# A change to a kernel

A Trainium2 kernel in raw Bass. Each change is traced through the code before it is run; then its result is given, and at the end why.

## The inputs

From the reference program:

~~~python
D_MODEL = 1024
BATCH = 1
SEQ = 512
DEPTH = 2
GRID_W = 64
CTX_LEN = 256
HEAD_DIM = 64
N_GROUPS = 4
MIX_WIDTH = D_MODEL
GROUP_WIDTH = MIX_WIDTH // N_GROUPS
GROUP_HEADS = GROUP_WIDTH // HEAD_DIM
Q_BLOCK = 128
ROPE_THETA = 10000.0
NORM_EPS = 1e-6
NEG_INF = -1e30
GQA_KV_HEADS = 2
MLA_Q_RANK = D_MODEL // 4
MLA_KV_RANK = D_MODEL // 8
MLA_NOPE_DIM = 64
MLA_ROPE_DIM = 32
MLA_V_DIM = GROUP_WIDTH // GROUP_HEADS
RWKV_DECAY_LORA = 64
RWKV_ICLR_LORA = 64
RWKV_GATE_LORA = 160
RWKV_GN_EPS = 64e-5
SWA_KV_HEADS = 2
WINDOW = 128
D_FF = 4 * D_MODEL
A_COLS = GROUP_WIDTH + 2 * GQA_KV_HEADS * HEAD_DIM
B_COLS = MLA_Q_RANK + MLA_KV_RANK + MLA_ROPE_DIM
C_COLS = 3 * GROUP_WIDTH + RWKV_DECAY_LORA + RWKV_ICLR_LORA + RWKV_GATE_LORA
D_COLS = GROUP_WIDTH + 2 * SWA_KV_HEADS * HEAD_DIM
IN_COLS = A_COLS + B_COLS + C_COLS + D_COLS
IN_CUTS = (A_COLS, A_COLS + B_COLS, A_COLS + B_COLS + C_COLS)
kernel_name = 'hybrid_parallel_group_flow_block'
~~~

The reference program's inputs, by name, type and shape:

~~~text
x: float32 [1, 512, 1024]
c: float32 [1, 1024]
ctx: float32 [1, 256, 1024]
c_ctx: float32 [1024]
w_mod: float32 [2, 1024, 6144]
b_mod: float32 [2, 6144]
g_pre_mix: float32 [2, 1024]
g_post_mix: float32 [2, 1024]
g_pre_mlp: float32 [2, 1024]
g_post_mlp: float32 [2, 1024]
w_in: float32 [2, 1024, 2496]
gqa_q_norm: float32 [2, 64]
gqa_k_norm: float32 [2, 64]
mla_q_norm: float32 [2, 256]
mla_kv_norm: float32 [2, 128]
mla_w_uq: float32 [2, 256, 384]
mla_w_ukv: float32 [2, 128, 512]
rwkv_mu: float32 [2, 1056]
rwkv_w0: float32 [2, 2, 256]
rwkv_w2: float32 [2, 2, 64, 256]
rwkv_a0: float32 [2, 2, 256]
rwkv_a2: float32 [2, 2, 64, 256]
rwkv_k_k: float32 [2, 2, 256]
rwkv_k_a: float32 [2, 2, 256]
rwkv_r_k: float32 [2, 4, 64]
rwkv_g2: float32 [2, 160, 256]
rwkv_ln_w: float32 [2, 256]
rwkv_ln_b: float32 [2, 256]
swa_sink: float32 [2, 4]
w_out: float32 [2, 1024, 1024]
w_mlp1: float32 [2, 1024, 4096]
w_mlp2: float32 [2, 4096, 1024]
~~~

## The kernel

This version passes the check below. Parts that the changes do not touch are left out, as marked.

~~~python
from contextlib import ExitStack
import concourse.bass as bass
from concourse import mybir
import numpy as np
ALU = mybir.AluOpType
ACT = mybir.ActivationFunctionType
AX = mybir.AxisListType
F32 = mybir.dt.float32
BF16 = mybir.dt.bfloat16
F32R = mybir.dt.float32r
ds = bass.ds
P = 128
DM = 1024
# ... lines 14 to 17 left out
NBL, NBC = LAT // P, CTX // P
NB = NBL + NBC
# ... lines 20 to 41 left out
DECAY = 0.6065306597126334
CH = 64
LEVELS = (2, 4, 8, 16, 32)
FAR = 1e30
A_Q, A_K, A_V, D_Q, D_K, D_V, C_Q, C_KV = 0, 2, 3, 4, 6, 7, 8, 10
R_R, R_K, R_V, R_WA, R_GL, R_MISC = 11, 13, 15, 17, 18, 19
LAST = DEPTH - 1
OUT_ORDER = (0, 1, 2, 3, 6, 7, 4, 5)
# ... lines 50 to 52 left out
PC = {}
_at = 0
for _name, _n in (("b_mod", 48), ("g_pre_mix", 8), ("g_post_mix", 8), ("g_pre_mlp", 8), ("g_post_mlp", 8),
                  ("q_norm", 1), ("k_norm", 1), ("cq_norm", 2), ("ckv_norm", 1), ("mu", 9), ("w0", 4), ("a0", 4),
                  ("k_k", 4), ("k_a", 4), ("r_k", 2), ("sink", 4)):
    PC[_name] = _at
    _at += _n
NPC = _at
# ... lines 61 to 67 stand in the diff
W_P, W_PT, W_QT = 14336, 15872, 17408
W_KD, W_G, W_LN = 0, 3072, 17920
W_W2A2, W_G2A, W_G2B, W_SMASK, W_SG, W_A, W_RN = 6400, 7424, 7680, 7936, 8704, 11776, 14848
W_SCAN, SCAN_HALF = 4608, 6400
ABR, AKR, AN, AV, TN, TT, ZZ, TOKS, XM = 0, 1024, 2048, 2560, 3072, 3584, 4096, 5120, 6144
RM, NS_ = TN, ABR
WORK = 18432
F_SLAB = NZ * TOK
F_WORK = F_SLAB + SLOTS * SLAB
FLAT = F_WORK + WORK
W_HI, W_LO, W_SPLIT = 0, KT * TOK, 14336
def backbone(nc, xT_d, cT_d, pcol_d, constf_d, constm_d, rope_d, wmask_d, wmod_d, win_d, wout_d, w1_d, w2_d,
             uq_d, ukv_d, w2a2_d, g2_d, ln_d, smask_d, out_d):
    with ExitStack() as ctx:
# ... lines 82 to 85 left out
        def sem(name):
            return ctx.enter_context(nc.semaphore(name))
# ... lines 88 to 93 left out
        kf = sb("kf", NKF * P)
        km = sb("km", NKM, BF16)
# ... lines 96 to 102 left out
        bon = sb("bon", NB * 4)
        dec = sb("dec", 8 * NB)
        eps = sb("eps", 1)
        ps = ctx.enter_context(nc.psum_tensor("ps", [P, 4096], F32))
# ... lines 107 to 113 left out
        halves = bd.rearrange("p (j i) -> p i j", j=2)
# ... lines 115 to 143 left out
        mix = hT[:, 4 * TOK:6 * TOK].rearrange("p (b f) -> p b f", b=NB)
# ... lines 145 to 156 left out
        pre_hi, pre_lo = (part_hi, None, part_mlp), part_h
        o_hi, o_lo = part_hi, part_h
        h1_hi, h1_lo = part_hi, part_lo
        h1 = zv[:, 2 * KT:2 * KT + 2, :]
        yT = zv[:, 0:KT, :]
        sq = zv[:, KT:2 * KT, :]
        NS, RS, SUMS = 2048, 2560, 1024
# ... lines 164 to 170 stand in the diff
        vtok = zT[:, 8 * TOK:10 * TOK].rearrange("p (b f) -> p b f", b=NB)
        bonus_in = zv[:, R_K:R_K + 2, :]
        yrev = zT[:, R_K * TOK:(R_K + 2) * TOK].rearrange("p (b f) -> p b f", b=NB)
        w2a2, g2a, g2b = wv(W_W2A2, 1024), wv(W_G2A, 256), work[0:32, W_G2B:W_G2B + 256]
        smask = wv(W_SMASK, TOK)
        sg, aa, rn = wv(W_SG, 4, TOK), wv(W_A, 4, TOK), wv(W_RN, 4, TOK)
        def cells(half, off, *dims):
            return bass.AP(flat, 64 * max(half, 0) * FLAT + off, [[FLAT, P if half < 0 else 64], *dims])
        def bank(half, off, *dims):
            return bass.AP(ps, 64 * max(half, 0) * 4096 + off, [[4096, P if half < 0 else 64], *dims])
        C1 = [1, 64]
        RV, DI = F_SLAB, F_SLAB + 6 * 512
        CHD, RING = 15 * TOK, 15 * TOK + 2048
        HALF = [F_WORK + W_SCAN + x * SCAN_HALF for x in range(2)]
        ei = wv(W_RN, 4, TOK)
        FOUR = ((0, 0), (1, 1), (0, 1), (1, 0))
# ... lines 187 to 256 left out
        s_gate = sem("s_gate")
# ... lines 258 to 266 left out
        s_bonin = sem("s_bonin")
        s_bonps = sem("s_bonps")
        s_bon = sem("s_bon")
        def pair(name):
            return [sem(f"{name}{g}") for g in range(2)]
        s_aa = sem("s_aa")
        s_cs, s_ex, s_dec = sem("s_cs"), sem("s_ex"), sem("s_dec")
        s_D, s_DI, s_ake = pair("s_D"), pair("s_DI"), pair("s_ake")
        s_ab, s_abm, s_ak, s_akm = pair("s_ab"), pair("s_abm"), pair("s_ak"), pair("s_akm")
        s_tn, s_tt = pair("s_tn"), pair("s_tt")
# ... lines 277 to 289 stand in the diff
        s_ote = sem("s_ote")
        s_otl = sem("s_otl")
        s_out = sem("s_out")
        def nblocks(l):
            return NB if l < LAST else NBL
        def heads_before(l, b):
            return 12 * (NB * l + b)
        def pairs_before(l, b):
            return 6 * (NB * l + b)
# ... lines 299 to 302 left out
        def mixed(l):
            return 1 + 6 * (NB * (l + 1) if l < LAST else NB * l + NBL)
# ... lines 305 to 309 left out
        STEPS = 3
        B_CTX, B_IN, B_OUT = slice(4, 6), slice(1, 3), slice(0, 4, 3)
        ident2 = km[:, M_ID:M_ID + 64]
        def visit(l, s):
            return STEPS * l + s
# ... lines 315 to 345 left out
        def _(sp):
# ... lines 347 to 349 left out
            sp.dma_start(kf[:, :], constf_d).then_inc(s_const, 16)
# ... lines 351 to 359 left out
            for l in range(DEPTH):
                if l == 0:
# ... lines 362 to 365 left out
                    sp.dma_start(zT[:, 0:NKM], constm_d).then_inc(s_maskraw, 16)
# ... lines 367 to 371 left out
                for x in range(2):
                    sp.wait_ge(s_R[x], 2 * visit(l, STEPS))
                for n in range(KT):
                    q = n % SLOTS
                    if n == 1:
                        sp.wait_ge(s_st, stepped(l, STEPS - 1) + 3)
# ... lines 378 to 381 left out
                with sp.Fori(0, FFG) as i:
                    for half, src in ((0, w1_d), (1, w2_d)):
                        for k in range(KT):
                            q = k % SLOTS
                            sp.wait_ge(s_used[q], 1 + i * 4 + (used[0] + 2 * half + k // SLOTS))
# ... lines 387 to 400 left out
        def _(pool):
            ch = Chain(pool, s_pool)
            for first in (s_S, s_ev, s_ev2, s_P, s_T, s_O, s_pta, s_ptd, s_on, s_h1, *s_used, *s_tile):
                pool.sem_inc(first, 1)
            def split(q, fill, tile, hi_done=None):
                src = slab[:, q * SLAB:(q + 1) * SLAB]
                if hi_done is None:
                    pool.wait_ge(s_slab[q], (fill + 1) * 16)
                    pool.wait_ge(s_tile[(q - 2) % SLOTS], tile + (2 if q >= 2 else 1))
                    pool.sem_inc(s_sawslab, 1)
# ... lines 411 to 431 left out
            for l in range(DEPTH):
# ... lines 433 to 445 left out
                for i in range(NBL):
                    pool.wait_ge(s_S, 1 + heads_before(l, i))
                    pool.tensor_copy(kwin, zv[:, D_V, i * P:i * P + 384]).then_inc(s_kw, 1)
                    pool.wait_ge(s_O, 1 + 6 * (NB * l + i))
# ... lines 450 to 460 left out
                pool.sem_inc(s_shift, 1)
# ... lines 462 to 497 left out
                for f in range(2):
                    pool.tensor_tensor(bonus_in[:, f, :], bonus_in[:, f, :], zv[:, R_R + f, :],
                                       ALU.mult).then_inc(s_bonin, 1)
# ... lines 501 to 509 left out
                for x in range(2):
                    pool.wait_ge(s_y[x], answered(l, STEPS))
# ... lines 512 to 515 left out
        def _(act):
            nc_ = nc.scalar
            def par(l, name, k=0):
                return pcol[:, l * NPC + PC[name] + k:l * NPC + PC[name] + k + 1]
# ... lines 520 to 534 left out
            def root(n, nb):
                act.wait_ge(s_ssq, n + 1)
                nc_.activation(rcol[:, 0:nb], ps[:, NS:NS + nb] if narrow(n) else rcol[:, 0:nb], ACT.Sqrt,
                               scale=1.0 / DM,
# ... lines 539 to 546 left out
            for l in range(DEPTH):
                def mod_rows(done, n, bank_at, row, col):
                    act.wait_ge(done, n)
                    nc_.activation(row[:, col * 512:(col + 1) * 512], ps[:, bank_at * 512:(bank_at + 1) * 512],
                                   ACT.Copy).then_inc(s_modrow, 1)
# ... lines 552 to 570 left out
                for n, tile in enumerate(ORDER):
# ... lines 572 to 575 left out
                    nc_.activation(zv[:, tile, 0:t], ps[:, (q % 2) * 1024:(q % 2) * 1024 + t], ACT.Copy).then_inc(s_ev, 1)
# ... lines 577 to 584 left out
                for n in range(12):
                    if n == 2:
                        act.wait_ge(s_roped, 11 * l + 6)
                        nc_.activation(kB[64:96], zv[64:96, R_MISC, :].unsqueeze(1).to_broadcast([32, 4, TOK]),
                                       ACT.Copy).then_inc(s_krc, 1)
# ... lines 590 to 608 left out
                def queries(group, off):
                    if group == 1:
                        nc_.activation(qb[0:96], qB[0:96, :, ds(off, P)], ACT.Copy, scale=96.0 ** -0.5).then_inc(s_qb, 1)
                    else:
                        q, tile, done, sign = ((qa, A_Q, s_qa, 1.0), None, (qd, D_Q, s_qd, -1.0))[group]
                        nc_.activation(q, zv[:, tile:tile + 2, ds(off, P)], ACT.Copy, scale=0.125 * sign).then_inc(done, 1)
# ... lines 615 to 625 left out
                def turned(b, h):
                    pair = pairs_before(l, b) + h // 2
                    act.wait_ge(s_T, 1 + heads_before(l, b) + h + 1)
                    if pair >= 2:
                        act.wait_ge(s_O, 1 + pair - 1)
                    w = LAT if b < NBL else P
                    nc_.activation(turned_probs[pair % 2][:, h % 2, 0:w], ps[:, 2048:2048 + w], ACT.Copy).then_inc(s_pta, 1)
                def over_sums(b, p):
                    pair = pairs_before(l, b) + p
                    act.wait_ge(s_spr, pair + 1)
                    act.wait_ge(s_on, 1 + pair)
                    nc_.activation(over_sum, ps[:, SPREAD_AT:SPREAD_AT + P], ACT.Copy).then_inc(s_spre, 1)
# ... lines 638 to 659 left out
                act.wait_ge(s_qd, NB * l + nblocks(l))
# ... lines 661 to 664 left out
                nc_.activation(zv[0:32, R_MISC, :], zv[0:32, R_MISC, :], ACT.Sigmoid).then_inc(s_gate, 1)
                for n in range(4):
                    nc_.activation(rn[:, n, :], zv[:, R_K + n % 2, :], ACT.Square, scale=par(l, "k_k", n)).then_inc(s_kkq, 1)
                mod_rows(s_used[SLOTS - 1], F_REST[l] + 4, 4, scan_rows, 0)
                for n in range(12):
                    if n == 7:
                        mod_rows(s_used[SLOTS - 1], F_REST[l] + 5, 4, scan_rows, 1)
                    if n == 2:
                        act.wait_ge(s_kks, l + 1)
                        nc_.activation(small[:, 0:48], ps[:, KS:KS + 48], ACT.Sqrt).then_inc(s_kkr, 1)
# ... lines 675 to 694 left out
                for n in range(4):
# ... lines 696 to 698 left out
                    nc_.activation(dec[:, 2 * NB * n:2 * NB * (n + 1)], src[:, end:TOK:CH], ACT.Exp,
                                   scale=-DECAY).then_inc(s_dec, 1)
                    nc_.activation(ei[:, n, :], src, ACT.Exp, scale=DECAY).then_inc(s_ex, 1)
                    act.wait_ge(s_dec, 4 * l + n + 1)
                    nc_.activation(cs[:, n, :], src, ACT.Exp, scale=-DECAY).then_inc(s_ex, 1)
                mod_rows(s_used[SLOTS - 1], F_REST[l] + 7, 4, scan_rows, 0)
                def masked_keys(s, x):
                    act.wait_ge(s_ak[x], visit(l, s) + 1)
                    nc_.activation(cells(-1, HALF[x] + AKR, [1, 1024]), ps[:, 2048 * x + 1024:2048 * x + 2048],
                                   ACT.Copy).then_inc(s_ake[x], 1)
                def outputs(s, x):
                    act.wait_ge(s_y[x], answered(l, s) + 1)
                    for g in range(2):
# ... lines 712 to 715 left out
                        nc_.activation(dst[:, 0], bank(-1, o, [64, 2], C1), ACT.Copy)
                        for c in range(2):
                            ins = nc_.activation(dst[64 * c:64 * c + 64, 1], bank(1 - c, o + 512, [64, 2], C1), ACT.Copy)
                    ins.then_inc(s_ye[x], 1)
                def group_root(sl, n):
                    act.wait_ge(s_rout, 4 * l + n)
                    var = small[:, 48:72].rearrange("p (b h) -> p b h", h=4)[:, sl]
                    nc_.activation(var, var, ACT.Sqrt).then_inc(s_rt, 1)
                def out_part(f, t):
                    if f in (4, 5):
                        act.wait_ge(s_ot, 2 * l + 2)
                        src = ps[:, 2048 + (f % 2) * 1024:2048 + (f % 2) * 1024 + t]
# ... lines 728 to 733 stand in the diff
                    n = visit(l, s)
                    if s == 0:
                        masked_keys(s, 0)
                        masked_keys(s, 1)
                    for x in range(2):
# ... lines 739 to 767 stand in the diff
                                       ACT.Copy).then_inc(s_Ne[x], 1)
                    if s == STEPS - 1 and l < LAST:
                        group_root(B_CTX, 1)
                    for x in range(2):
                        if l < LAST or s:
                            outputs(s, x)
                        if s < STEPS - 1:
                            masked_keys(s + 1, x)
                for f in OUT_ORDER[4:6]:
                    out_part(f, t)
                group_root(B_IN, 2 - l)
                group_root(B_OUT, 3 - l)
                for f in OUT_ORDER[6:8]:
                    out_part(f, t)
                t = TOK if l < DEPTH - 1 else LAT
                with act.Fori(0, KT // SLOTS) as i:
                    for q in range(SLOTS):
# ... lines 785 to 787 left out
                        nc_.activation(zT[:, ds(i * (SLOTS * TOK) + q * TOK, t)], src, ACT.Copy).then_inc(s_ev, 1)
# ... lines 789 to 795 left out
                with act.Fori(0, FFG) as i:
                    for n in range(2, 2 * KT):
# ... lines 798 to 801 left out
                        nc_.activation(whi[q % 2], slab[:, q * SLAB:(q + 1) * SLAB], ACT.Copy).then_inc(s_whi, 1)
# ... lines 803 to 809 left out
        def _(dve):
# ... lines 811 to 820 left out
            V.tensor_reduce(pick[:, :].rearrange("p (i m) -> p i m", m=2),
                            bass.AP(kf, K_ID * P, [[NKF * P, P], [0, 64], [1, 2], [32, 4]]), AX.X, ALU.add).then_inc(s_silu, 1)
# ... lines 823 to 831 left out
            def token_sums(n, t):
# ... lines 833 to 836 left out
                V.tensor_reduce(rcol[:, 0:t // P], own, AX.X, ALU.add).then_inc(s_ssq, 1)
# ... lines 838 to 884 left out
            for l in range(DEPTH):
# ... lines 886 to 890 left out
                dve.sem_inc(s_modT, 1)
# ... lines 892 to 905 left out
                if l == 0:
                    dve.wait_ge(s_maskraw, 16)
                    V.tensor_copy(km[:, :], zT[:, 0:NKM]).then_inc(s_masks, 1)
# ... lines 909 to 921 left out
                for n, (where, tile) in enumerate(ROPES):
# ... lines 923 to 935 left out
                    V.tensor_tensor(dst, x, tmp, ALU.add).then_inc(s_roped, 1)
                dve.wait_ge(s_paire, 12 * (l + 1))
                columns(2, 0, 2, COL_PREP)
                def peak(b, h):
# ... lines 940 to 943 left out
                    if h >= 8:
                        edge = wmask[:, (1, 0, 0, 2)[b]] if b < NBL else wmask[:, 0, 384:640]
                        sink = 22 + ROWS_OF[h]
                        V.tensor_tensor_reduce(out=src, in0=src, in1=edge, scale=1.0, scalar=omm[:, sink:sink + 1],
                                               op0=ALU.add, op1=ALU.min, accum_out=nm).then_inc(s_nm, 1)
                    else:
                        V.tensor_reduce(nm, src, AX.X, ALU.max, negate=True).then_inc(s_nm, 1)
                def turned(b, h):
                    pair = pairs_before(l, b) + h // 2
                    dve.wait_ge(s_T, 1 + heads_before(l, b) + h + 1)
                    if pair >= 2:
                        dve.wait_ge(s_O, 1 + pair - 1)
                    a, n_ = (P, P) if b >= NBL else (LAT, P if h >= 8 else CTX)
                    V.tensor_copy(turned_probs[pair % 2][:, h % 2, a:a + n_], ps[:, 2560:2560 + n_]).then_inc(s_ptd, 1)
                def inverse_sums(b, p):
                    sm = small[:, 16 + 2 * p:18 + 2 * p]
                    dve.wait_ge(s_P, 1 + heads_before(l, b) + 2 * p + 2)
                    if p >= 4:
                        dve.wait_ge(s_es, 4 * (NB * l + b) + 2 * p - 6)
                        ch.link(V.tensor_tensor(sm, sm, small[:, 32 + 2 * p:34 + 2 * p], ALU.add))
                    V.reciprocal(sm, sm).then_inc(s_sum, 1)
                def normed(b, p):
                    pair = pairs_before(l, b) + p
                    dve.wait_ge(s_O, 1 + pair + 1)
                    dve.wait_ge(s_spre, pair + 1)
# ... lines 969 to 1064 left out
                def variances(sl):
                    ch.link(V.tensor_reduce(by_head(spans, sl), heads(squared, PAIR_), AX.X, ALU.add))
                    V.tensor_scalar(by_head(spans, sl), by_head(spans, sl), 1.0 / 64, GN_EPS, ALU.mult,
                                    ALU.add).then_inc(s_rout, 1)
                def scaled(sl, roots):
# ... lines 1070 to 1073 left out
                    return V.tensor_tensor(mix[:, sl], yrev[:, sl], shift[:, sl], ALU.add)
                def out_rest(f):
                    dve.wait_ge(s_ote, KT * l + OUT_ORDER.index(f) + 1)
                    src = ps[:, 2048 + (f % 2) * 1024:2048 + (f % 2) * 1024 + nbk * P] if f in (4, 5) else hv[:, f, 0:nbk * P]
                    V.tensor_tensor(o_lo[:, f, 0:nbk * P], src, o_hi[:, f, 0:nbk * P], ALU.subtract).then_inc(s_otl, 1)
                for s in range(STEPS):
                    n = visit(l, s)
                    for x in range(2):
                        h, o = HALF[x], 2048 * x
                        dve.wait_ge(s_ab[x], n + 1)
                        ch.link(V.tensor_tensor(
                            cells(-1, h + TT, [256, 2], [64, 4], C1), bank(-1, o, [128, 2], [256, 4], C1),
                            bass.AP(km, M_PAIR, [[NKM, P], [64, 2], [0, 4], C1]), ALU.mult))
                        V.tensor_tensor(cells(-1, h + ABR, [256, 4], [1, 256]), bank(-1, o, [256, 4], [1, 256]),
                                        km[:, M_AB:M_AB + 256].unsqueeze(1).to_broadcast([P, 4, 256]),
                                        ALU.mult).then_inc(s_abm[x], 1)
                        ch.link(V.tensor_tensor(cells(-1, h + TT, [64, 8], C1), cells(-1, h + TT, [64, 8], C1),
# ... lines 1091 to 1116 stand in the diff
                        dve.wait_ge(s_DI[x], n + 1)
                        for part, add in ((64, DI + x * 512), (0, RV + (2 * s + x) * 512)):
                            V.tensor_tensor(cells(-1, h + RM + part, [512, 2], [128, 4], C1),
                                            bank(-1, o + part, [512, 2], [128, 4], C1),
                                            cells(-1, add, [256, 2], [64, 4], C1), ALU.add).then_inc(s_R[x], 1)
                    if s == 0:
                        dve.wait_ge(s_bonin, 2 * (l + 1))
                        dve.wait_ge(s_bon, l + 1)
                        ch.link(V.tensor_tensor(heads(shift, B_ALL), heads(vtok, B_ALL), wide(bon, B_ALL), ALU.mult))
# ... lines 1126 to 1130 left out
                    for k in range(4 if s < STEPS - 1 else 3):
# ... lines 1132 to 1135 left out
                        add = cells(-1, HALF[x] + NS_, [384, 2], [1, 128]) if i == 0 else \
                            cells(-1, HALF[x] + NS_ + 128, [128, 2], [1, 128])
                        V.tensor_tensor(cells(-1, state(s, k + 1), [128, 2], [1, 128]),
                                        bank(-1, 2048 * x + 1024 + 512 * i, [128, 2], [1, 128]), add,
                                        ALU.add).then_inc(s_st, 1)
# ... lines 1141 to 1154 left out
                dve.wait_ge(s_ye[0], answered(l, STEPS))
# ... lines 1156 to 1160 left out
                dve.wait_ge(s_ye[1], answered(l, STEPS))
# ... lines 1162 to 1183 left out
                with dve.Fori(0, FFG) as i:
# ... lines 1185 to 1192 left out
                    for k in range(KT):
                        dve.wait_ge(s_tile[k % SLOTS], 1 + i * 4 + (TILES * l + T_MLP + 2 + k // SLOTS + 1))
                        o = 2048 + (k % 2) * 1024
                        V.tensor_tensor(yT[:, k, 0:t], yT[:, k, 0:t], ps[:, o:o + t], ALU.add).then_inc(s_ev2, 1)
# ... lines 1197 to 1200 left out
        def _(pe):
            def mm(out, lhsT, rhs, start=True, stop=True):
                return pe.matmul(out, lhsT, rhs, start=start, stop=stop)
# ... lines 1204 to 1278 left out
            for l in range(DEPTH):
# ... lines 1280 to 1428 left out
                def scores(b, p):
# ... lines 1430 to 1432 left out
                    pe.wait_ge((s_qa, s_qb, s_qd)[grp], NB * l + b + 1)
# ... lines 1434 to 1468 left out
                def spread_sums(b, p):
                    pair = pairs_before(l, b) + p
                    pe.wait_ge(s_sum, pair + 1)
                    if pair:
                        pe.wait_ge(s_spre, pair)
# ... lines 1474 to 1478 left out
                def output(b, p):
                    win, pair, done = b < NBL, pairs_before(l, b) + p, heads_before(l, b) + 2 * p + 2
                    pe.wait_ge(s_pta, 1 + done)
                    pe.wait_ge(s_ptd, 1 + done)
                    pe.wait_ge(s_on, 1 + pair)
# ... lines 1484 to 1519 left out
                for n in range(12):
# ... lines 1521 to 1529 left out
                    elif n < 10:
                        if n == 2:
                            pe.wait_ge(s_gate, 2 * l + 1)
# ... lines 1533 to 1566 left out
                for s in range(STEPS):
# ... lines 1568 to 1602 left out
                    for x in range(2):
                        o = 2048 * x + 512
                        pe.wait_ge(s_abm[x], n + 1)
                        for g in range(2):
                            b = blocks(s, x)[g]
                            for f in range(2):
                                ins = pe.transpose(ps[:, o + g * 256 + f * P:o + g * 256 + (f + 1) * P],
                                                   nkk[:, 2 * g + f, b * P:(b + 1) * P], ident)
                        ins.then_inc(s_an[x], 1)
                    def seen(x):
                        h, o = HALF[x], 2048 * x + 1536
                        pe.wait_ge(s_akm[x], n + 1)
                        for g in range(2):
                            for p in range(2):
                                for f in range(2):
                                    for c in range(2):
                                        ins = mm(bank(c, o + g * 256 + (2 * p + f) * 64, C1),
# ... lines 1620 to 1664 stand in the diff
                        pe.wait_ge(s_ane[x], n + 1)
                        for g in range(2):
                            for p in range(2):
                                for f in range(2):
                                    for c in range(2):
                                        q, r = h + ABR + p * 512 + f * 256 + g * P + 64, h + TOKS + g * 256 + f * P + p * 64
                                        ins = mm(bank(c, o + g * 512 + (2 * p + f) * P, [1, P]),
                                                 cells(c, h + TN + g * 256 + (2 * p + f) * 64, C1),
                                                 cells(c, q, [r - q, 2], C1))
# ... lines 1674 to 1681 stand in the diff
                                for c, p in FOUR:
                                    ins = mm(bank(p, o + c * 512 + g * 256 + f * P, [1, P]),
                                             cells(c, h + AN + g * 256 + f * P + p * 64, C1),
                                             cells(c, h + ZZ + g * 512 + (2 * p + f) * P, [1, P]))
                        ins.then_inc(s_RM[x], 1)
                    for x in range(2):
                        h, o = HALF[x], 2048 * x
                        for g in range(2):
                            for f in range(2):
                                for kind in range(2):
                                    for c, p in FOUR:
                                        k = h + TOKS + 512 + g * 256 + f * P + p * 64 if kind else \
                                            h + ZZ + g * 512 + (2 * p + f) * P + 64
                                        v = values(s, x, g, c, p, f) if kind else \
                                            cells(c, h + AV + g * 256 + (2 * p + f) * 64, C1)
                                        ins = mm(bank(p, o + c * 512 + g * P + f * 64, C1), cells(c, k, C1), v,
                                                 kind == 0, kind == 1)
                        ins.then_inc(s_N[x], 1)
                    def within(x):
                        h, o = HALF[x], 2048 * x + 256
                        for g in range(2):
                            for f in range(2):
                                for kind in range(2):
                                    for p, c in FOUR:
                                        k = h + AKR + p * 512 + f * 256 + g * P + 64 if kind else \
                                            h + ZZ + g * 512 + (2 * p + f) * P
                                        v = values(s, x, g, c, p, f) if kind else \
                                            cells(c, h + AV + g * 256 + (2 * p + f) * 64, C1)
# ... lines 1710 to 1759 left out
                pe.wait_ge(s_ye[0], answered(l, STEPS))
                keep_clock(0, 6)
                def out_part(n, a, b, tiles):
                    o = n * 1024
                    for k in tiles:
                        if n == 0 and a == 0:
                            pe.wait_ge(s_otl, KT * l + 1 + OUT_ORDER.index(k))
                        w1, w2 = (w[n][:, k * P:(k + 1) * P] for w in (whi, wlo))
                        mm(ps[:, o + a:o + b], w1, o_hi[:, k, a:b], k == OUT_ORDER[0], False)
                        mm(ps[:, o + a:o + b], w1, o_lo[:, k, a:b], False, False)
                        ins = mm(ps[:, o + a:o + b], w2, o_hi[:, k, a:b], False, k == OUT_ORDER[-1])
                    return ins
                spans = ((0, LAT), (LAT, TOK)) if t == TOK else ((0, LAT),)
                for n in range(2):
                    pe.wait_ge(s_used[n], fills[0] + 2)
                    if n:
                        pe.wait_ge(s_ye[1], answered(l, STEPS))
# ... lines 1777 to 1818 left out
def constants():
    kf = np.zeros((NKF, P, P), np.float32)
    kf[K_ID] = np.eye(P)
    kf[K_ONES] = 1.0
    kf[K_BD, 0:64, 0:64] = kf[K_BD, 64:, 64:] = 1.0
    inv = {d: (np.float32(10000.0) ** (-np.arange(d // 4, dtype=np.float32) / np.float32(d // 4))).astype(np.float32)
           for d in (64, 32)}
    t = np.arange(LAT)
    place = ((t // 64).astype(np.float32), (t % 64).astype(np.float32))
    def rotation(dim, base, size, matrix, cos, sin):
        n = dim // 4
        for part in range(2):
            ang = place[part][None, :] * inv[dim][:, None]
            for half in range(2):
                at = base + part * 2 * n + half * n
                other = base + part * 2 * n + (1 - half) * n
                cos[at:at + n] = np.cos(ang)
                sin[at:at + n] = np.sin(ang)
                for j in range(n):
                    matrix[other + j, at + j] = -1.0 if half == 0 else 1.0
    rope = np.zeros((4, P, LAT), np.float32)
    rope[2] = 1.0
    for base in (0, 64):
        rotation(64, base, P, kf[K_ROT64], rope[0], rope[1])
    rotation(32, 64, 96, kf[K_ROT96], rope[2], rope[3])
    km = np.zeros((P, NKM), np.float32)
    s, t = np.arange(P)[:, None] % CH, np.arange(CH)[None, :]
    for g in range(2):
        before = (lambda a, b: a < b) if g == 0 else (lambda a, b: a > b)
        km[:, M_AB + g * P:M_AB + g * P + CH] = before(s, t)
        km[:, M_AB + g * P + CH:M_AB + (g + 1) * P] = before(s, t) | (s == t)
# ... lines 1850 to 1857 stand in the diff
    key = np.arange(384)[None, :] - P
    for n, b in enumerate((1, 0, NBL - 1)):
        at = b * P + key
        wmask[n, :, 0:384] = np.where((np.abs(row - key) <= P) & (at >= 0) & (at < LAT), 0.0, FAR)
    smask = np.ones((P, TOK), np.float32)
    smask[:, ::CH] = 0.0
    return (kf.transpose(1, 0, 2).reshape(P, -1), km,
            rope.transpose(1, 0, 2), wmask.transpose(1, 0, 2), smask)
def kernel(**inputs):
    import concourse.bacc as bacc
    from concourse.bass_utils import run_bass_kernel_spmd
    a = {k: np.asarray(v) for k, v in inputs.items()}
# ... lines 1870 to 1876 left out
    heads = lambda at: [np.arange(at + (2 * g + r) * 64, at + (2 * g + r) * 64 + 64) for r in range(2) for g in range(2)]
    cols = [*heads(ga), np.arange(ga + 256, ga + 512), *heads(gd), np.arange(gd + 256, gd + 512),
            np.arange(gb, gb + 384), np.arange(gc, gc + 1024), np.arange(gc + 1024, gc + 1056), np.full(32, -1),
            np.arange(gb + 384, gb + 416), np.full(32, -1)]
    cols = np.concatenate(cols)
    w_in = np.concatenate([a["w_in"], np.zeros((L, DM, 1), np.float32)], axis=2)[:, :, cols]
# ... lines 1883 to 1891 left out
    kf, km, rope, wmask, smask = constants()
# ... lines 1893 to 1920 left out
~~~

## The check

Each version is built for the chip and then run in the instruction-level simulator with its race detector on. The run must end, and the outputs must be finite and agree with the reference within bounds. A version can fail by a data race, a semaphore race, a deadlock, NaN or inf, wrong values, a read of memory that it has not written, or a refusal by the build. The simulator fills memory that was never written with NaN and refuses most reads of bytes that still belong to an earlier tile.

## Change 1, to the kernel above

~~~diff
--- before.py
+++ after.py
@@ -61,7 +61,7 @@
 K_ID, K_ONES, K_BD, K_ROT64, K_ROT96 = range(5)
 NKF = 5
 M_AB, M_PAIR, M_STEP = 0, 256, 384
-M_ID = M_STEP + 64 * len(LEVELS)
+M_ID = M_STEP + P * len(LEVELS)
 NKM = M_ID + 64
 W_QB, W_KB, W_VB, W_VA, W_VD = 0, 3072, 6144, 7680, 8448
 W_ROPE, W_WMASK, W_UQ, W_UKV = 9472, 11520, 13440, 7168
@@ -164,7 +164,7 @@
         rs = ps[:, RS:RS + TOK]
         rcol = small[:, 80:80 + NB]
         AS, ASPREAD = 2900, (2048, 3072, 2048, 3072, 2048)
-        KS, BONUS = 3844, 2048 + 1024 + 256
+        KS, BONUS = 3844, 2048 + 512 + 256
         kd, gtok = wv(W_KD, 4, TOK), wv(W_G, NB, 256)
         lnw, lnb = wv(W_LN, 256), wv(W_LN + 256, 256)
         nkk, bh, cs = zv[:, 0:4, :], zv[:, 4:8, :], zv[:, 15:19, :]
@@ -277,13 +277,12 @@
         s_kt, s_ke = pair("s_kt"), pair("s_ke")
         s_an, s_ane = pair("s_an"), pair("s_ane")
         s_av, s_ave = pair("s_av"), pair("s_ave")
-        s_X, s_Xm, s_Tp = pair("s_X"), pair("s_Xm"), pair("s_Tp")
-        s_Z, s_Za, s_Zd = pair("s_Z"), pair("s_Za"), pair("s_Zd")
+        s_X, s_Xm, s_Tp, s_tr = pair("s_X"), pair("s_Xm"), pair("s_Tp"), pair("s_tr")
+        s_Z, s_Ze = pair("s_Z"), pair("s_Ze")
         s_RM, s_R, s_N, s_Ne = pair("s_RM"), pair("s_R"), pair("s_N"), pair("s_Ne")
         s_c, s_st = sem("s_c"), sem("s_st")
         s_y, s_ye = pair("s_y"), pair("s_ye")
         s_whi = sem("s_whi")
-        s_seen = sem("s_seen")
         s_sawslab = sem("s_sawslab")
         s_rout = sem("s_rout")
         s_ot = sem("s_ot")
@@ -728,6 +727,11 @@
                     else:
                         src = hv[:, f, 0:t]
                     nc_.activation(o_hi[:, f, 0:t], src, ACT.Copy).then_inc(s_ote, 1)
+                def transposed(n, j):
+                    for x in range(2):
+                        act.wait_ge(s_tr[x], 5 * n + j + 1)
+                        nc_.activation(cells(-1, HALF[x] + TT, [P, 2], [256, 2], [1, P]),
+                                       bank(-1, 2048 * x + 1280, [512, 2], [P, 2], [1, P]), ACT.Copy).then_inc(s_tt[x], 1)
                 nbk = NB if l < DEPTH - 1 else NBL
                 t = nbk * P
                 for s in range(STEPS):
@@ -739,29 +743,30 @@
                         act.wait_ge(s_kt[x], n + 1)
                         nc_.activation(cells(-1, HALF[x] + TOKS, [1, 1024]), ps[:, 2048 * x + 1024:2048 * x + 2048],
                                        ACT.Copy).then_inc(s_ke[x], 1)
-                    for x in range(2):
                         act.wait_ge(s_an[x], n + 1)
                         nc_.activation(cells(-1, HALF[x] + AN, [1, 512]), ps[:, 2048 * x + 512:2048 * x + 1024],
                                        ACT.Copy).then_inc(s_ane[x], 1)
+                    for j in range(len(LEVELS)):
+                        transposed(n, j)
+                        if s == 0 and j == 0:
+                            act.wait_ge(s_bonin, 2 * (l + 1))
+                            for f in range(2):
+                                ins = nc_.activation(bonus_in[:, f, :], bonus_in[:, f, :], ACT.Identity,
+                                                     scale=par(l, "r_k", f))
+                            ins.then_inc(s_gate, 1)
+                        if s == STEPS - 1 and j < 4:
+                            out_part(OUT_ORDER[j], t)
                     if s == 0:
-                        act.wait_ge(s_bonin, 2 * (l + 1))
-                        for f in range(2):
-                            ins = nc_.activation(bonus_in[:, f, :], bonus_in[:, f, :], ACT.Identity, scale=par(l, "r_k", f))
-                        ins.then_inc(s_gate, 1)
+                        act.wait_ge(s_bonps, l + 1)
+                        nc_.activation(bon[:, :], ps[:, BONUS:BONUS + NB * 4], ACT.Copy).then_inc(s_bon, 1)
                     for x in range(2):
                         act.wait_ge(s_av[x], n + 1)
                         nc_.activation(cells(-1, HALF[x] + AV, [1, 512]), ps[:, 2048 * x + 1536:2048 * x + 2048],
                                        ACT.Copy).then_inc(s_ave[x], 1)
-                    if s == STEPS - 1:
-                        for f in OUT_ORDER[0:4]:
-                            out_part(f, t)
-                    if s == 0:
-                        act.wait_ge(s_bonps, l + 1)
-                        nc_.activation(bon[:, :], ps[:, BONUS:BONUS + NB * 4], ACT.Copy).then_inc(s_bon, 1)
                     for x in range(2):
                         act.wait_ge(s_Z[x], n + 1)
                         nc_.activation(cells(-1, HALF[x] + ZZ, [1, 512]), ps[:, 2048 * x:2048 * x + 512],
-                                       ACT.Copy).then_inc(s_Za[x], 1)
+                                       ACT.Copy).then_inc(s_Ze[x], 1)
                     for x in range(2):
                         act.wait_ge(s_N[x], n + 1)
                         nc_.activation(cells(-1, HALF[x] + NS_, [1, 512]), bank(-1, 2048 * x, [512, 2], [1, 256]),
@@ -1091,26 +1096,27 @@
                                                 ident2.unsqueeze(1).to_broadcast([P, 8, 64]), ALU.add))
                         V.transpose(cells(-1, h + TN, [1, 512]), cells(-1, h + TT, [1, 512])).then_inc(s_tn[x], 1)
                     for j, half in enumerate(LEVELS):
-                        m = M_STEP + 64 * j
+                        m = M_STEP + P * j
                         for x in range(2):
                             dve.wait_ge(s_X[x], 5 * n + j + 1)
-                            V.tensor_tensor(cells(-1, HALF[x] + XM, [128, 2], [32, 4], [1, 32]),
-                                            bank(-1, 2048 * x, [128, 2], [32, 4], [1, 32]),
-                                            bass.AP(km, m, [[NKM, P], [32, 2], [0, 4], [1, 32]]),
-                                            ALU.mult).then_inc(s_Xm[x], 1)
+                            for p in range(2):
+                                ins = V.tensor_tensor(cells(-1, HALF[x] + XM + p * P, [64, 2], [half, 64 // half], [1, half]),
+                                                      bank(-1, 2048 * x + p * 512, [128 + half, 2],
+                                                           [2 * half, 64 // half], [1, half]),
+                                                      bass.AP(km, m, [[NKM, P], [64, 2], [half, 64 // half], [1, half]]),
+                                                      ALU.mult)
+                            ins.then_inc(s_Xm[x], 1)
                         for x in range(2):
                             dve.wait_ge(s_Tp[x], 5 * n + j + 1)
-                            t = cells(-1, HALF[x] + TN, [256 + half, 2], [2 * half, 128 // half], [1, half])
-                            V.tensor_tensor(t, t, bank(-1, 2048 * x + 1024, [128, 2], [half, 128 // half], [1, half]),
-                                            ALU.add).then_inc(s_tn[x], 1)
-                            if j < len(LEVELS) - 1:
-                                dve.wait_ge(s_tn[x], 6 * n + j + 2)
-                                V.transpose(cells(-1, HALF[x] + TT, [1, 512]),
-                                            cells(-1, HALF[x] + TN, [1, 512])).then_inc(s_tt[x], 1)
+                            for p in range(2):
+                                t = cells(-1, HALF[x] + TN + p * P, [256 + half, 2], [2 * half, 64 // half], [1, half])
+                                ins = V.tensor_tensor(t, t, bank(-1, 2048 * x + 1024 + p * 512, [64, 2],
+                                                                 [half, 64 // half], [1, half]), ALU.add)
+                            ins.then_inc(s_tn[x], 1)
                     for x in range(2):
                         dve.wait_ge(s_Z[x], n + 1)
                         V.tensor_copy(cells(-1, HALF[x] + ZZ + 512, [1, 512]),
-                                      ps[:, 2048 * x + 512:2048 * x + 1024]).then_inc(s_Zd[x], 1)
+                                      ps[:, 2048 * x + 512:2048 * x + 1024]).then_inc(s_Ze[x], 1)
                     for x in range(2):
                         h, o = HALF[x], 2048 * x + 1024
                         dve.wait_ge(s_RM[x], n + 1)
@@ -1620,45 +1626,49 @@
                                                  cells(c, h + AKR + p * 512 + f * 256 + g * P, C1),
                                                  values(s, x, g, c, p, f))
                         ins.then_inc(s_av[x], 1)
-                    for j, half in enumerate(LEVELS):
+                    for x in range(2):
+                        pe.wait_ge(s_ane[x], n + 1)
+                        pe.wait_ge(s_ke[x], n + 1)
+                    with pe.Fori(0, len(LEVELS)) as j:
                         for x in range(2):
                             h, o = HALF[x], 2048 * x
-                            pe.wait_ge(s_tn[x], 6 * n + j + 1)
+                            pe.wait_ge(s_tn[x], j + (6 * n + 1))
                             for g in range(2):
-                                for p in range(2):
-                                    for f in range(2):
-                                        for c in range(2):
-                                            ins = mm(bank(c, o + g * P + (2 * p + f) * 32, [1, 32]),
-                                                     cells(c, h + ABR + p * 512 + f * 256 + g * P, C1),
-                                                     cells(c, h + TN + g * (256 + half) + (2 * p + f) * 64,
-                                                           [2 * half, 32 // half], [1, half]))
+                                for f in range(2):
+                                    for p, c in FOUR:
+                                        ins = mm(bank(c ^ p, o + 1280 + p * 512 + g * P + f * 64, C1),
+                                                 cells(c, h + TN + g * 256 + (2 * p + f) * 64, C1),
+                                                 kf[64 * c:64 * c + 64, K_ID * P + 64 * c:K_ID * P + 64 * c + 64])
+                            ins.then_inc(s_tr[x], 1)
+                            for g in range(2):
+                                for f in range(2):
+                                    for p, c in FOUR:
+                                        ins = mm(bank(c ^ p, o + p * 512 + g * P + f * 64, C1),
+                                                 cells(c, h + ABR + p * 512 + f * 256 + g * P, C1),
+                                                 cells(c, h + TN + g * 256 + (2 * p + f) * 64, C1))
                             ins.then_inc(s_X[x], 1)
-                        if s == 0 and j == 2:
-                            pe.wait_ge(s_gate, 2 * l + 2)
-                            for b in range(NB):
-                                for f in range(2):
-                                    c = BONUS + b * 4 + 2 * f
-                                    ins = mm(ps[:, c:c + P], bonus_in[:, f, b * P:(b + 1) * P], halves)
-                            ins.then_inc(s_bonps, 1)
                         for x in range(2):
                             h, o = HALF[x], 2048 * x + 1024
-                            pe.wait_ge(s_Xm[x], 5 * n + j + 1)
-                            if j == 0:
-                                pe.wait_ge(s_ke[x], n + 1)
-                            else:
-                                pe.wait_ge(s_tt[x], 4 * n + j)
-                            if s == 0 and j == 2 and x == 1:
-                                pe.wait_ge(s_bon, l + 1)
+                            pe.wait_ge(s_Xm[x], j + (5 * n + 1))
+                            pe.wait_ge(s_tt[x], j + (5 * n + 1))
                             for g in range(2):
-                                for p in range(2):
-                                    for f in range(2):
-                                        for c in range(2):
-                                            ins = mm(bank(c, o + g * P + (2 * p + f) * 32, [1, 32]),
-                                                     cells(c, h + TT + g * 256 + (2 * p + f) * 64, C1),
-                                                     cells(c, h + XM + g * P + (2 * p + f) * 32, [1, 32]))
+                                for f in range(2):
+                                    for p, c in FOUR:
+                                        ins = mm(bank(c, o + p * 512 + g * 64 + f * 32, [1, 32]),
+                                                 cells(c ^ p, h + TT + g * 256 + (2 * p + f) * 64, C1),
+                                                 cells(c ^ p, h + XM + p * P + g * 64 + f * 32, [1, 32]))
                             ins.then_inc(s_Tp[x], 1)
-                            if j == 1:
-                                seen(x)
+                    if s == 0:
+                        pe.wait_ge(s_gate, 2 * l + 2)
+                        for b in range(NB):
+                            for f in range(2):
+                                c = BONUS + b * 4 + 2 * f
+                                ins = mm(ps[:, c:c + P], bonus_in[:, f, b * P:(b + 1) * P], halves)
+                        ins.then_inc(s_bonps, 1)
+                    for x in range(2):
+                        seen(x)
+                    if s == 0:
+                        pe.wait_ge(s_bon, l + 1)
                     for x in range(2):
                         h, o = HALF[x], 2048 * x
                         pe.wait_ge(s_tn[x], 6 * n + 6)
@@ -1674,8 +1684,7 @@
                         ins.then_inc(s_Z[x], 1)
                     for x in range(2):
                         h, o = HALF[x], 2048 * x + 1024
-                        pe.wait_ge(s_Za[x], n + 1)
-                        pe.wait_ge(s_Zd[x], n + 1)
+                        pe.wait_ge(s_Ze[x], 2 * n + 2)
                         pe.wait_ge(s_ave[x], n + 1)
                         for g in range(2):
                             for f in range(2):
@@ -1850,8 +1859,8 @@
         km[:, M_PAIR + g * CH:M_PAIR + (g + 1) * CH] = (s // 2 == t // 2) & before(s, t)
         for j, h in enumerate(LEVELS):
             first = np.concatenate([np.arange(h) + b + g * h for b in range(0, CH, 2 * h)])[None, :]
-            km[:, M_STEP + 64 * j + 32 * g:M_STEP + 64 * j + 32 * (g + 1)] = (s // (2 * h) == first // (2 * h)) & \
-                (s // h != first // h)
+            far = (s // (2 * h) == first // (2 * h)) & (s // h != first // h)
+            km[:, M_STEP + P * j + CH * g:M_STEP + P * j + CH * (g + 1)] = np.concatenate([far, far], axis=1)
     km[:, M_ID:M_ID + CH] = s == t
     row = np.arange(P)[:, None]
     wmask = np.zeros((3, P, 640), np.float32)
~~~

### Trace

1. The hunks, in order.
   - Constants: each `M_STEP` mask grows from 64 to 128 columns, moving `M_ID` and `NKM`.
   - `BONUS` moves from column 3328 (bank 6) to 2816 (bank 5).
   - Semaphores: `s_tr` is added, `s_Za`/`s_Zd` merge into `s_Ze`, and `s_seen` goes.
   - ACT helper: `transposed` copies PSUM to `TT`.
   - ACT body: `AN` copies, the bonus scale, `out_part` and the `bon` copy move.
   - DVE: masks and adds are split by `p`, and its level transposes into `TT` go.
   - PE: levels become a `pe.Fori`. Identity matmuls are added, X and Tp spread over two banks per x, and bonus and `seen` move behind the loop.
   - PE: the wait before RM becomes `s_Ze`.
   - `constants()`: the step masks are doubled in width.

2. Constants. `M_STEP = 384` and five levels of 128 give `M_ID = 1024` and `NKM = 1088`. Both `constm_d` into `zT[:, 0:NKM]` and the copy into `km` use `NKM`. Level 4, g = 1 occupies 960..1023, just below `M_ID`. `XM = 6144` plus 256 columns ends at 6400 = `SCAN_HALF`. This closes.

3. Bonus. The last start is 2816 + 5*4 + 2 = 2838 (with NB = 6), and 128 columns end at 2966, inside bank 5 (2560..3071). Bank 5 also holds X for x = 1, p = 1. Is DVE still reading it? PE waited `s_Xm[1]` at `j + (5 * n + 1)`, 5n+5 on the last trip, so the masks have read it. Z reuses bank 5 only after `pe.wait_ge(s_bon, l + 1)`. This closes.

4. Semaphore counts. For n = 0, x = 0:
   - `s_tn` is 1 after the initial DVE transpose; the loop waits are 1, 2, 3, 4, 5, and the fifth add makes it 6, as Z requires. For n = 1 the first wait is 7.
   - `s_tr`, `s_X`, `s_Xm`, `s_Tp` and `s_tt` each rise by 5 per visit, now with ACT raising `s_tt`; waits are 5n+j+1.
   - `s_Ze` gets one ACT and one DVE increment per visit, with the wait at 2n+2. Neither engine can reach its next increment before the next `s_Z`, which PE raises after that wait.
   These match.

5. First trip of the loop, x = 0. PE waits `s_ane[0]` and `s_ke[0]`, so banks 1, 2 and 3 are evacuated; `s_tn` shows DVE past its masks of bank 0. The identity matmul writes 1280 + p*512 + g*128 + f*64, that is 1280..1535 (bank 2) and 1792..2047 (bank 3). X writes 0..255 and 512..767 (banks 0 and 1). ACT reads banks 2 and 3 while PE writes X elsewhere. Tp then waits `s_tt` and `s_Xm`.

   Can two row tiles meet in one bank and quadrant? The output half is `c ^ p` and the bank follows `p`, so each bank half has one row half c. For Tp the output half is c and the row half `c ^ p`, again unique per bank half. The Trainium skill warns of row tiles sharing a bank × quadrant; this arrangement avoids that.

6. Data layout. The transpose of block (c, p) lands on half `c ^ p`; `transposed` copies it to `TT + p*128 + g*256 + f*64` without changing partitions. X lands on the same half, is masked there into `XM + p*128 + g*64`, and Tp contracts over `c ^ p`, returning to c. For half = 2 the mask view is 2 × 32 × 2 = 128 elements on each side; for half = 32 it is 2 × 2 × 32. The doubled `far` rows cover f = 0 and 1. The DVE add into `TN + p*128` with g step `256 + half` reads Tp at p*512 + g*64. These agree.

7. `TT` reuse. ACT at level 0 overwrites what DVE's initial transpose read; `s_tr` comes after PE's wait on `s_tn`, incremented by that transpose. At level 3, ACT overwrites `TT` after the `s_tr` whose PE wait on `s_tn` covers DVE's wait on the preceding Tp. This closes.

8. Loop exit. The last Tp trip (j = 4) writes `bank(c, o + p * 512 + g * 64 + f * 32, [1, 32])` with o = 2048x + 1024. For p = 1 that is columns 1536..1663 of x = 0 (bank 3) and 3584..3711 of x = 1 (bank 7). DVE reads these at `bank(-1, 2048 * x + 1024 + p * 512, ...)`, then raises `s_tn[x]` to 6n+6. Inside the loop that read is protected by the next trip's `pe.wait_ge(s_tn[x], j + (6 * n + 1))`. There is no next trip after j = 4.

   What does PE do next? For s = 1 and 2, directly `seen(x)`. It sets o = 2048x + 1536, waits `s_akm[x], n + 1`, and writes `bank(c, o + g * 256 + (2 * p + f) * 64, C1)`: 1536..2047 for x = 0 and 3584..4095 for x = 1. Those are the Tp columns just produced for p = 1. The wait on `s_tn[x], 6 * n + 6` comes only afterwards, before Z.

9. Could `s_akm` order this read by a hidden dependency? Its increment is in omitted code. In the passing kernel, though, `seen` ran at j == 1, before PE issued levels 2 to 4, and DVE's last add needs level 4's Tp. So `s_akm` at n + 1 cannot depend on that add, or the old kernel would have locked; the diff does not alter its producer. For s = 0 the intervening `s_gate` wait depends on ACT's bonus scale after `transposed(n, 0)`, and the bonus matmuls order nothing with DVE's level-4 add. No ordering closes the suspicion.

   The old `seen` at j == 1 also wrote bank 3, but old Tp lived entirely in bank 2 (1024..1279 of x), so no wait was needed there.

10. How close in time? For x = 1, n = 1: Tp ends with 16 small matmuls, `s_Tp[1]` releases DVE, and DVE does two adds, p = 0 then p = 1. PE meanwhile runs `seen(0)`, 16 matmuls, then `seen(1)` into bank 7. DVE may also still be on x = 0 first. The accesses share bytes, banks and quadrants. The Trainium skill states that TensorE writing and VectorE reading one bank × quadrant together is a collision, and that engines are ordered only by semaphores.

11. Remaining places. ACT's `kt` and `AN` copies per x follow PE's production with no cycle visible. `out_part` for f in the first four now runs between levels; the addresses of `o_hi` are in omitted lines, so no claim is made. `s_gate` still reaches 2l+1 and 2l+2.

12. The counts, layout and mask widths hold, so a deadlock or wrong-index fault is not expected. The standing fault is `seen` overwriting banks 3 and 7 while DVE's level-4 add of Tp is unordered with it. It exists in every visit and does not depend on the data. The forecast is a data race on PSUM reported by the detector.

Verdict before the run: it fails with a data race (chance of passing: 5 in 100).

### Result

The version failed with a data race.

~~~text
PsumBankConflict: PSUM bank conflict (core 0): PE WRITE(ps) and the earlier DVE READ(ps) both use PSUM bank 3, partitions 0-31, and nothing orders them: the earlier instruction is DVE instruction #436 and engine PE is only synchronized with DVE instructions through #434.
Prior Instruction I-4617 : DVE TensorTensor out=[dt.float32@flat_set+27264:[[37888, 128], [288, 2], [64, 2], [1, 32]]] in=[dt.float32@flat_set+27264:[[37888, 128], [288, 2], [64, 2], [1, 32]], dt.float32@ps_set+1536:[[4096, 128], [1, 128]]] op=AluOpType.add  update:S[s_tn0]++1
Current Instruction I-9321 :  PE Matmult wait:S[s_akm0]>=1 out=[dt.float32@ps_set+1536:[[4096, 64], [1, 64]]] in=[dt.float32@flat_set+7168:[[37888, 64], [1, 64]], dt.float32@flat_set+25088:[[37888, 64], [1, 64]]] start_tensor_calc=True stop_tensor_calc=True tile_size=(64, 64) tile_position=(0, 0) 
~~~

## Trying a fix

Step 8 found this fault: bank 3, partitions 0-31, is the p = 1 half of Tp for x = 0. DVE instruction #436, which raises `s_tn0`, still reads it when `seen(0)` writes column 1536 under `s_akm0` alone; PE knows DVE only through #434. `seen(1)` has the same slip in bank 7.

~~~diff
--- before.py
+++ after.py
@@ -1667,4 +1667,5 @@
                         ins.then_inc(s_bonps, 1)
                     for x in range(2):
+                        pe.wait_ge(s_tn[x], 6 * n + 6)
                         seen(x)
                     if s == 0:
~~~

The sixth increment of `s_tn[x]` in a visit comes from the p = 1 add, the later of the two DVE reads, so each `seen(x)` now follows both. That add needs only level 4's Tp, already issued by PE, so no cycle arises. Bank 5 for the bonus is covered by `s_Xm[1]` and `s_bon`. The remaining risk is a second fault in the later visits or in the moved `out_part`, whose `o_hi` addresses are left out. Chance of passing: 85 in 100.

The patched version passed the check.

The run confirms that the added `pe.wait_ge(s_tn[x], 6 * n + 6)` puts `seen(x)` behind both adds; the patched version was not run on a chip. The patch cures the fault, for both x. It gives up the overlap of `seen(x)` with the level-4 adds of the same x; since DVE takes x = 0 first, `seen(1)` now also follows the adds of x = 0. The same wait before Z is now redundant but harmless. The `out_part` hunk was not tested alone.

## Why change 1 failed

Rule, from the message and the Trainium skill's PSUM page: a PE write and a VectorE read of one bank and quadrant must be ordered by semaphores, directly or through other engines. In the kernel before the change, `seen` used the same columns, but Tp filled only 1024..1279 of each x, in another bank. A chip is exposed too: the page gives an error and wrong read data for such a collision, and here the same bytes are overwritten.

The trace in hindsight. The forecast of the trace was right. Step 8 decided it, and step 9 ruled out `s_akm` as a hidden order by the old position of `seen` at j == 1. Step 11 left `out_part` open because of omitted lines; the patched version keeps that placement and passes, so the simulator accepts it there. The trace named no second fault, and the patched run showed none.

To carry over. When a loop's PSUM output is spread over more banks, or a block is moved behind the loop, check the output banks of what runs after the loop against the last trip's readers: a wait at the head of the next trip does not cover them.
